# A change to a kernel

A Trainium2 kernel in Tile. Each change is traced through the code before it is run; then its result is given, and at the end why.

## The inputs

From the reference program:

~~~python
D_MODEL = 2048
BATCH = 1
SEQ = 256
DEPTH = 2
CTX_LEN = 256
GRID_W = 64
D_MIX = D_MODEL
D_CONV = D_MIX // 2
D_RET = D_MIX - D_CONV
RET_HEADS = 8
RET_HEAD_DIM = D_RET // RET_HEADS
CONV_WIDTH = 3
CHUNK = 128
D_IN = 4 * D_CONV + 4 * D_RET
ROPE_BASE = 10000.0
RET_DECAY_OFFSET = 5.0
EPS = 1e-6
DEPTH_2 = 1
HEAD_DIM = 128
MIX_WIDTH = D_MODEL
N_HEADS_TOTAL = MIX_WIDTH // HEAD_DIM
N_HEADS_SB = N_HEADS_TOTAL // 2
N_HEADS_DIL = N_HEADS_TOTAL - N_HEADS_SB
SB_WIDTH = N_HEADS_SB * HEAD_DIM
DIL_WIDTH = N_HEADS_DIL * HEAD_DIM
IN_WIDTH = 3 * (SB_WIDTH + DIL_WIDTH)
IN_SPLITS = (SB_WIDTH, 2 * SB_WIDTH, 3 * SB_WIDTH, 3 * SB_WIDTH + DIL_WIDTH, 3 * SB_WIDTH + 2 * DIL_WIDTH)
D_FF = -(-8 * D_MODEL // (3 * 256)) * 256
PLI_DIM = 256
BLOCK = 128
DIL_GROUPS = ((128, 1), (512, 4), (2048, 16))
NUM_BUCKETS = 32
MAX_DISTANCE = 2048
RMS_EPS = 1e-6
_first_inputs = second_inputs
_narrow_inputs = second_inputs
_drawn_inputs = setup_inputs
def setup_inputs(seed=0):
    out = dict(first_inputs(seed))
    for name, value in second_inputs(seed + 1).items():
        if name != "x":
            out[name + "_2"] = value
    return out
def setup_inputs(seed=0):
    import zlib
    import numpy as np
    out = dict(_drawn_inputs(seed))
    spreads = {}
    factors = {}
    for name, (base, spread) in spreads.items():
        noise = np.random.default_rng([zlib.crc32(name.encode()), seed]).standard_normal(out[name].shape)
        drawn = base * np.exp(spread * noise) if base else spread * noise
        out[name] = jnp.asarray(drawn.astype(out[name].dtype))
    for name, factor in factors.items():
        out[name] = (out[name] * factor).astype(out[name].dtype)
    return out
~~~

## The kernel

This version passes the check below. Parts that the changes do not touch are left out, as marked.

~~~python
import math
from contextlib import ExitStack
import numpy as np
import concourse.bass as bass
import concourse.tile as tile
from concourse import mybir
from concourse._compat import with_exitstack
F32 = mybir.dt.float32
F32R = mybir.dt.float32r
BF16 = mybir.dt.bfloat16
AF = mybir.ActivationFunctionType
ALU = mybir.AluOpType
AX = mybir.AxisListType
PSUM = bass.MemoryType.PSUM
DRAM = bass.MemoryType.DRAM
P = 128
D = 2048
KT = D // P
L = 256
DFF = 5632
FT = DFF // P
EPS = 1e-6
NEG = -1e30
PRI = 400
HOT = 1000
HS = 128.0 ** -0.5
PLACE = 224
STEP = 32
CA = {}
CR = {}
CB = {}
def _layout(d, spec):
    o = 0
    for n, w in spec:
        d[n] = (o, o + w)
        o += w
    return o
NCA = _layout(CA, [("ident", 128), ("ones", 128), ("pad", 2), ("nhalf", 8)])
NCR = _layout(CR, [("ropec", 256), ("ropes", 256), ("dabs", 128), ("dsg", 128), ("pos", 8)])
NCB = _layout(CB, [("negtri", 128), ("negones", 128), ("md", 128), ("cmul", 384),
                   ("onehot", 384), ("negm", 384)])
VEC_ROWS = [
# ... lines 43 to 78 left out
    mult = (d >= 0) * ((d <= 128) * 1.0 + (d % 4 == 0) + (d % 16 == 0))
# ... lines 80 to 92 left out
def blocks(w):
    r, n = w.shape
    return w.reshape(r // (2 * P), 2, P, n // 512, 512).transpose(3, 0, 2, 1, 4)
def mod_blocks(w):
    first = w[0, :, :2 * D].reshape(D, 2, 8, 256).transpose(0, 2, 1, 3).reshape(D, 2 * D)
    return np.concatenate([blocks(first), blocks(w[0, :, 2 * D:]), blocks(w[1])])
def features(a):
    t, f = a.shape
    return a.T.reshape(f // P, P, t).transpose(1, 0, 2)
# ... lines 102 to 117 left out
def arrange(v):
    return [
        ("x", features(v["x"][0])), ("ctx", features(v["ctx"][0])), ("vec", vectors(v)),
        ("w_mod", mod_blocks(v["w_mod"])), ("w_in", np.stack([blocks(w) for w in v["w_in"]])),
        ("ret_decay_f", v["ret_decay_f"]), ("ret_decay_b", v["ret_decay_b"]),
        ("w_out", np.stack([blocks(w) for w in v["w_out"]])), ("p", features(v["p_2"][0, 0])),
        ("w_in_2", blocks(v["w_in_2"][0])), ("w_out_2", blocks(v["w_out_2"][0])), ("rel_bias", v["rel_bias_2"]),
        ("w_gate_up", blocks(v["w_gate_up_2"][0])), ("w_down", blocks(v["w_down_2"][0])),
        ("w_pli_gate", blocks(v["w_pli_gate_2"][0])), ("w_pli_proj", blocks(v["w_pli_proj_2"][0]))]
@with_exitstack
def kernel_body(ctx: ExitStack, tc: tile.TileContext, x, cx, vec, w_mod, w_in, ret_decay_f, ret_decay_b,
# ... lines 129 to 133 left out
    def mk(pool, shape, tag, dt=F32, bufs=None):
        uid[0] += 1
        return pool.tile(shape, dt, tag=tag, name=f"{tag}_{uid[0]}", bufs=bufs)
    consts = ctx.enter_context(tc.tile_pool(name="consts", bufs=1))
    wraw = ctx.enter_context(tc.tile_pool(name="wraw", bufs=4))
    wsp = ctx.enter_context(tc.tile_pool(name="wsp", bufs=1))
    rp = ctx.enter_context(tc.tile_pool(name="rp", bufs=1))
    sm = ctx.enter_context(tc.tile_pool(name="sm", bufs=2))
    tb = ctx.enter_context(tc.tile_pool(name="tb", bufs=3))
    dram = ctx.enter_context(tc.tile_pool(name="dram", bufs=1, space=DRAM))
    ctx.enter_context(tc.manual_schedule(engines={mybir.EngineType.PE}))
    psm = ctx.enter_context(tc.tile_pool(name="psm", bufs=5, space=PSUM))
    pss = ctx.enter_context(tc.tile_pool(name="pss", bufs=3, space=PSUM))
    def main_ps():
        return mk(psm, [P, 512], "mm")
    def side_ps():
        return mk(pss, [P, 512], "sd")
    ca = mk(consts, [P, NCA], "ca")
    sqa = [mk(consts, [P, L], f"sqa{s}") for s in range(2)]
    vecs = mk(consts, [P, 3 * P], "vecs")
    nc.scalar.dma_start(out=vecs, in_=vec)
    nc.scalar.dma_start(out=ca, in_=kca)
    def C(name, rows=P):
        a, b = CA[name]
        return ca[:rows, a:b]
    ident, ones = C("ident"), C("ones")
    V = {}
    for g, rows in enumerate(VEC_ROWS):
        o = g * P
        for n, cnt in rows:
            V[n] = vecs[:, o:o + cnt]
            o += cnt
    def hot():
        return tc.high_priority(offset=HOT)
    def rsq(v, n, tag="rq"):
        r = mk(sm, [P, n], tag)
        with hot():
            nc.gpsimd.tensor_tensor(out=r, in0=v, in1=C("nhalf")[:, :n], op=ALU.pow)
        return r
    def mean_eps(ps, n, width):
        v = mk(sm, [P, n], "mv")
        with hot():
            nc.vector.tensor_scalar(out=v, in0=ps, scalar1=1.0 / width, scalar2=EPS, op0=ALU.mult, op1=ALU.add)
        return v
    def tok_sums(accs):
        ps = side_ps()
        for a, acc in enumerate(accs):
            for t in range(2):
                nc.tensor.matmul(ps[:, 2 * a + t:2 * a + t + 1], lhsT=acc[:, t * P:(t + 1) * P],
                                 rhs=ones[:, 0:1], start=True, stop=True)
        return ps[:, :2 * len(accs)]
    def bcast_rows(r, n, tag):
        ps = side_ps()
        for t in range(n):
            dg = mk(sm, [P, P], "dg")
            with hot():
                nc.vector.tensor_scalar(out=dg, in0=ident, scalar1=r[:, t:t + 1], scalar2=None, op0=ALU.mult)
            nc.tensor.matmul(ps[:, t * P:(t + 1) * P], lhsT=ones, rhs=dg, start=True, stop=True)
        o = mk(sm, [P, n * P], tag, bufs=1)
        with hot():
            nc.scalar.copy(out=o, in_=ps[:, :n * P])
        return o
    class Side:
        def __init__(self, act, rate, num=1, den=1, new=False):
            self.new = new
            self.gens, self.act, self.cap, self.rate, self.num, self.den, self.c = [], [], act, rate, num, den, 0
        def step(self):
# ... lines 201 to 204 left out
            for _ in range(self.rate):
                if len(self.act) < self.cap and self.gens:
                    self.act.insert(0 if self.new else len(self.act), self.gens.pop(0))
                if self.act and self.act[0] not in seen:
                    g = self.act.pop(0)
                    try:
                        next(g)
                        self.act.append(g)
                        seen.append(g)
                    except StopIteration:
                        pass
        def drain(self):
            n, self.num, self.den = (self.num, self.den), 1, 1
            while self.gens or self.act:
                self.step()
            self.num, self.den = n
    def pair(pool, n, tag):
        b = mk(pool, [P, 2, n], tag, F32R)
        return b[:, 0, :], b[:, 1, :], b
    pumps = []
    def pump():
        for q in pumps:
            q.step()
    pri = [0]
    turn = [0]
    WB = 3
# ... lines 231 to 238 left out
    def shifted(tag, at):
        b = mk(wsp, [P, 1024 + STEP // 4], tag, F32R)
        return b[:, at // 4:at // 4 + 1024].rearrange("p (a n) -> p a n", a=2)
    def split(raw, nk, width, at):
        ring[0] = (ring[0] + 1) % WB
        hi, lo = (shifted(f"{part}{ring[0]}", at)[:, :nk, :width] for part in ("whi", "wlo"))
        with tc.high_priority(offset=pri[0]):
            nc.scalar.copy(out=hi, in_=raw)
            nc.vector.tensor_tensor(out=lo, in0=raw, in1=hi, op=ALU.subtract)
        return hi, lo
    class Block:
        def __init__(self, w, cols, mov, T, mode, nk, dst=None):
            self.w, self.cols, self.mov, self.T, self.mode, self.nk = w, cols, mov, T, mode, nk
            self.done = 0
            self.dst = dst or self.room
            self.nt = [wd // P if mode == "fm" else T // P for _, wd in cols]
            self.wide = mode == "fm" and T == L
            self.ps = None
        def room(self, n):
            turn[0] = (turn[0] + 1) % KT
            return mk(rp, [P, L], f"b{turn[0]}")
        def load(self, kk, col):
            c0, wd = col
            raw = mk(wraw, [P, 2, 512], "raw")[:, :len(kk), :wd]
            nc.sync.dma_start(out=raw, in_=self.w[c0 // 512, kk[0] // 2][:, :, c0 % 512:c0 % 512 + wd])
            return split(raw, len(kk), wd, 0 if self.wide else STEP)
        def steps(self, kk, ahead=False):
            if self.ps is None:
                self.ps = [[main_ps() for _ in range(n)] for n in self.nt]
            T, d0 = self.T, self.done
            self.done += len(kk)
            whl = [self.load(kk, col) for col in self.cols] if ahead else None
            if ahead:
                yield
            for ci, col in enumerate(self.cols):
                hi, lo = whl[ci] if ahead else self.load(kk, col)
                for n in range(self.nt[ci]):
                    ps = self.ps[ci][n]
                    s = slice(n * P, (n + 1) * P)
                    for a, k in enumerate(kk):
                        xh, xl, xb = self.mov(k)
                        if self.wide:
                            tri = [(hi[:, a, s], xb[:, :, :T]), (lo[:, a, s], xh[:, :T])]
                            o = [ps, ps[:, :T]]
                        elif self.mode == "fm":
                            tri = [(hi[:, a, s], xh[:, :T]), (hi[:, a, s], xl[:, :T]), (lo[:, a, s], xh[:, :T])]
                            o = [ps[:, :T]] * 3
                        else:
                            tri = [(xh[:, s], hi[:, a, :]), (xh[:, s], lo[:, a, :]), (xl[:, s], hi[:, a, :])]
                            o = [ps[:, :col[1]]] * 3
                        for b, (l_, r_) in enumerate(tri):
                            nc.tensor.matmul(o[b], lhsT=l_, rhs=r_, start=d0 + a == 0 and b == 0,
                                             stop=d0 + a == self.nk - 1 and b == len(tri) - 1)
                    if self.wide and self.done == self.nk:
                        f = self.dst(n)
                        with hot():
                            nc.scalar.copy(out=f, in_=ps[:, T:])
                            nc.vector.tensor_tensor(out=f, in0=ps[:, :T], in1=f, op=ALU.add)
                        self.ps[ci][n] = f
                    yield
                if not ahead:
                    pump()
        def unit(self, kk):
            for _ in self.steps(kk):
                pass
        def run(self, korder):
            for a in range(0, len(korder), 2):
                self.unit(korder[a:a + 2])
            return self.ps
    p1 = ExitStack()
    ap_ = p1.enter_context(tc.tile_pool(name="ap", bufs=1, side="right", reuse_waits="tile"))
    big = p1.enter_context(tc.tile_pool(name="big", bufs=1))
    mk(big, [P, 72], "pad")
    t1 = p1.enter_context(tc.tile_pool(name="t1", bufs=1))
    st0 = ExitStack()
    wst = st0.enter_context(tc.tile_pool(name="wst", bufs=3))
    at = None
    cr = mk(t1, [P, NCR], "cr")
    def R_(name):
        a, b = CR[name]
        return cr[:, a:b]
    xr = [None] * KT
    cr_ = [None] * KT
    rb = [None, None]
    xin = []
    for s, src in enumerate((x, cx)):
        for a in range(2):
            tag = ("qT", "kT", "v", "big1")[2 * s + a]
            xi = mk(big if tag == "big1" else t1, [P, 8, L], tag)
            xin.append(xi)
            for b in (0, 4):
                tc.keep_in_program_order(nc.sync.dma_start(out=xi[:, b:b + 4, :],
                                                           in_=src[:, 8 * a + b:8 * a + b + 4, :]))
            for b in range(8):
                (xr, cr_)[s][8 * a + b] = xi[:, b, :]
    s2 = smalls["s2"][:, :2 * KT].rearrange("p (k v) -> p k v", v=2)
    nc.scalar.activation(out=s2[:, :, 0], in_=V["c"], func=AF.Silu)
    nc.scalar.activation(out=s2[:, :, 1], in_=V["cctx"], func=AF.Silu)
    s2w = mk(t1, [P, 4 * KT], "s2w")
    nc.vector.tensor_copy(out=s2w[:, :2 * KT], in_=smalls["s2"][:, :2 * KT])
    nc.vector.memset(s2w[:, 2 * KT:], 0.0)
    def squares(s):
        for g in range(4):
            sq = mk(ap_, [P, 1024], f"a{14 + g % 2}")
            nc.scalar.activation(out=sq, in_=xin[2 * s + g // 2][:, 4 * (g % 2):4 * (g % 2) + 4, :]
                                 .rearrange("p k t -> p (k t)"), func=AF.Square)
            acc = mk(tb, [P, L], "tmp") if g else sqa[s]
            nc.vector.tensor_reduce(out=acc, in_=sq.rearrange("p (k t) -> p t k", k=4), axis=AX.X, op=ALU.add)
            if g:
                nc.vector.tensor_tensor(out=sqa[s], in0=sqa[s], in1=acc, op=ALU.add)
    modc = [[smalls[f"mod{l}{v}"] for v in range(2)] for l in range(2)]
    def mod_bg(todo):
        for l, cols, nv in todo:
            for cb in cols:
                acc = [mk(t1, [P, 512], f"macc{v}") for v in range(nv)]
                for kc in range(0, KT, 2):
                    raw = mk(wraw, [P, 2, 512], "raw")
                    nc.sync.dma_start(out=raw, in_=w_mod[12 * l + cb, kc // 2])
                    for a in range(2):
                        for v in range(nv):
                            sc = s2[:, kc + a, v:v + 1]
                            if kc + a == 0:
                                nc.vector.tensor_scalar(out=acc[v], in0=raw[:, a, :], scalar1=sc,
                                                        scalar2=None, op0=ALU.mult)
                            else:
                                nc.vector.scalar_tensor_tensor(out=acc[v], in0=raw[:, a, :], scalar=sc,
                                                               in1=acc[v], op0=ALU.mult, op1=ALU.add)
                    yield
                for v in range(nv):
                    ps = side_ps()
                    for n in range(4):
                        nc.tensor.transpose(ps[:, n * P:(n + 1) * P], acc[v][:, n * P:(n + 1) * P], ident)
                    col = mk(sm, [P, 4], "mcol")
                    nc.vector.tensor_reduce(out=col, in_=ps.rearrange("p (n t) -> p n t", n=4), axis=AX.X, op=ALU.add)
                    mod_add(l, v, cb * 4, 4, col)
    def mod_add(l, v, t0, n, ps):
        nc.vector.scalar_tensor_tensor(out=modc[l][v][:, t0:t0 + n], in0=ps,
                                       scalar=1.0 if KT <= t0 < 2 * KT else 0.0,
                                       in1=V[f"bm{l}"][:, t0:t0 + n], op0=ALU.add, op1=ALU.add)
    rows = {}
    def mod0_cols(j, weave):
        pr = side_ps()
        for g in range(4):
            raws = []
            for a in range(2):
                raws.append(mk(wst if a else wraw, [P, 2, 512], "raw"))
                nc.sync.dma_start(out=raws[a], in_=w_mod[j, 2 * g + a])
            for q in range(4):
                k = 4 * g + q
                nc.tensor.matmul(pr[32 * q:32 * q + 32, :], lhsT=s2w[:, 2 * k:2 * k + 32], rhs=raws[q // 2][:, q % 2, :],
                                 start=g == 0, stop=g == 3, tile_position=(0, 32 * q))
            if g == 3:
                row = mk(t1, [P, 512], "macc0")
                nc.scalar.copy(out=row, in_=pr)
                rows[j] = row
            weave(j, g)
    def mod0_turn(j):
        ps = side_ps()
        for n in range(4):
            nc.tensor.transpose(ps[:, n * P:(n + 1) * P], rows[j][:, n * P:(n + 1) * P], ident)
        col = mk(sm, [P, 4, 2], "mcol")
        nc.vector.tensor_reduce(out=col, in_=ps.rearrange("p (n q r) -> p n r q", n=4, q=4)[:, :, 0:2, :], axis=AX.X,
                                op=ALU.add)
        for v in range(2):
            for a in range(2):
                mod_add(0, v, a * KT + 2 * j, 2, col[:, 2 * a:2 * a + 2, v])
            m = modc[0][v][:, KT + 2 * j:KT + 2 * j + 2]
            nc.vector.tensor_tensor(out=m, in0=m, in1=V["nw0"][:, 2 * j:2 * j + 2], op=ALU.mult)
    A = [None] * KT
    def put_split(dst, col, src):
        hi, lo = (d[:, col:col + src.shape[-1]] for d in dst[:2])
        nc.scalar.copy(out=hi, in_=src)
        nc.vector.tensor_tensor(out=lo, in0=src, in1=hi, op=ALU.subtract)
    def make_hx(l, k):
        A[k] = pair(ap_, 512, f"a{k}")
        for s, res in enumerate((xr, cr_)):
            sh, sc = modc[l][s][:, k:k + 1], modc[l][s][:, KT + k:KT + k + 1]
            hi, lo = (d[:, s * L:(s + 1) * L] for d in A[k][:2])
            u = mk(tb, [P, L], "tmp")
            nc.vector.scalar_tensor_tensor(out=u, in0=rb[s], scalar=sc, in1=res[k], op0=ALU.mult, op1=ALU.mult)
            nc.scalar.activation(out=hi, in_=u, func=AF.Identity, bias=sh)
            nc.vector.scalar_tensor_tensor(out=lo, in0=u, scalar=sh, in1=hi, op0=ALU.add, op1=ALU.subtract)
    lgt = {}
    def layer_tables(l):
        lg = []
        for d, src in enumerate((ret_decay_f, ret_decay_b)):
            e = mk(t1, [P, 8], f"lg{d}")
            nc.sync.dma_start(out=e, in_=src[l].partition_broadcast(P))
            nc.scalar.activation(out=e, in_=e, func=AF.Exp)
            nc.vector.tensor_scalar(out=e, in0=e, scalar1=-1.0, scalar2=None, op0=ALU.mult)
            lg.append(e)
        lx = mk(t1, [P, 3, 8], "lx")
        for d in range(2):
            nc.vector.tensor_scalar(out=lx[:, d, :], in0=lg[d], scalar1=float(P), scalar2=None, op0=ALU.mult)
        nc.vector.tensor_scalar(out=lx[:, 2, :], in0=lg[1], scalar1=-1.0, scalar2=None, op0=ALU.mult)
        lgt["lx"] = lx
        dec = mk(t1, [P, 4, 2, 8], "dec")
        o = CR["pos"][0]
        for q in range(4):
            for a in range(2):
                nc.vector.tensor_scalar(out=dec[:, q, a, :], in0=lg[q % 2],
                                        scalar1=cr[:, o + 2 * q + a:o + 2 * q + a + 1], scalar2=None,
                                        op0=ALU.mult)
        nc.scalar.activation(out=dec, in_=dec, func=AF.Exp)
        lgt["lg"], lgt["dec"] = lg, dec
    def retention(l, h, qT, kT, v, streams, Y):
        lgf, lgb = (e[:, h:h + 1] for e in lgt["lg"])
        dec = lgt["dec"]
        dm = mk(at, [P, 4, P], "dm")
# ... lines 448 to 456 left out
        nc.gpsimd.affine_select(out=eb, in_=eb, pattern=[[-1, P]], compare_op=ALU.is_ge,
                                fill=0.0, base=0, channel_multiplier=1)
        nc.vector.tensor_tensor(out=dm[:, 0, :], in0=dm[:, 0, :], in1=eb, op=ALU.add)
        nc.vector.tensor_copy(out=dm[:, 3, :], in_=dm[:, 0, :])
        ps = side_ps()
        for t in range(2):
            nc.tensor.transpose(ps[:, t * P:(t + 1) * P], kT[:, L + t * P:L + (t + 1) * P], ident)
        kc = mk(at, [P, 2, P], "kc", bufs=1)
        nc.scalar.copy(out=kc, in_=ps[:, :L].rearrange("p (t e) -> p t e", t=2))
        vw = mk(at, [P, 2, 2, P], "vw", bufs=1)
        for t in range(2):
# ... lines 468 to 470 left out
        yield
        ps = side_ps()
        for t in range(2):
            nc.tensor.matmul(ps[:, :L], lhsT=kc[:, t, :], rhs=vw[:, t].rearrange("p d e -> p (d e)"),
                             start=(t == 0), stop=(t == 1))
        st = mk(at, [P, L], "st")
        nc.scalar.copy(out=st, in_=ps[:, :L])
        yield
        for s in range(streams):
            q0 = s * L
            ps = side_ps()
            for t in range(2):
                nc.tensor.matmul(ps[:, t * L:(t + 1) * L], lhsT=kT[:, q0 + t * P:q0 + (t + 1) * P],
                                 rhs=qT[:, q0:q0 + L], start=True, stop=True)
            sc = mk(at, [P, 512], "sc")
            nc.vector.tensor_tensor(out=sc, in0=ps, in1=dm.rearrange("p a b -> p (a b)"), op=ALU.mult)
            if s == 0:
                pq = side_ps()
                for t in range(2):
                    nc.tensor.matmul(pq[:, t * L:(t + 1) * L], lhsT=qT[:, t * P:(t + 1) * P], rhs=st,
                                     start=True, stop=True)
            yield
            po = side_ps()
            for t in range(2):
                for jt in range(2):
# ... lines 496 to 498 left out
            o = mk(at, [P, 2, P], "o")
            nc.scalar.copy(out=o, in_=po[:, :L].rearrange("p (t e) -> p t e", t=2))
            if s == 0:
                for t in range(2):
                    for d in range(2):
                        nc.vector.scalar_tensor_tensor(out=o[:, t, :], in0=pq[:, t * L + d * P:t * L + (d + 1) * P],
                                                       scalar=dec[:, d, t, h:h + 1], in1=o[:, t, :],
                                                       op0=ALU.mult, op1=ALU.add)
            yield
            mv = mk(sm, [P, 2, 2], "rmv")
            with hot():
                for t in range(2):
                    bs = mk(sm, [P, 6], "bs")
                    nc.vector.bn_stats(out=bs, in_=o[:, t, :])
                    nc.vector.bn_aggr(out=mv[:, t, :], in_=bs)
                ve = mk(sm, [P, 2], "ve")
                nc.vector.tensor_scalar(out=ve, in0=mv[:, :, 1], scalar1=EPS, scalar2=None, op0=ALU.add)
                r = rsq(ve, 2, "rr")
                for t in range(2):
                    nc.vector.tensor_scalar(out=o[:, t, :], in0=o[:, t, :], scalar1=mv[:, t, 0:1],
                                            scalar2=r[:, t:t + 1], op0=ALU.subtract, op1=ALU.mult)
            yield
            pt = side_ps()
            for t in range(2):
                nc.tensor.transpose(pt[:, t * P:(t + 1) * P], o[:, t, :], ident)
            y = mk(rp, [P, L], f"{'ab'[s]}{8 + h}")
            nc.scalar.activation(out=y, in_=pt[:, :L], func=AF.Copy, scale=V[f"gn{l}"][:, h:h + 1])
            Y[s][8 + h] = y
            yield
    def spill(l, streams):
        xs = dram.tile([KT, P, streams * L], F32, tag=f"xs{l}", name=f"xs{l}")
        def go(res):
            for k in range(KT):
                for s in range(streams):
                    nc.sync.dma_start(out=xs[k, :, s * L:(s + 1) * L], in_=res[s][k])
                yield
        dmaq.gens.append(go([list(xr), list(cr_)]))
        return xs
    dmaq = Side(1, 2)
    def layer(l):
        nonlocal at
        streams = 2 if l == 0 else 1
        T = streams * L
        mov = lambda k: A[k]
        ks = list(range(KT))
        wl = w_in[l]
        Y = [[None] * KT, [None] * KT]
        attq = Side(2, 2 - l, new=l == 1)
        pumps.append(attq)
        def col(name, half):
            return {"h": 0, "b": 1024, "c": 2048, "z": 3072, "q": 4096, "k": 5120, "v": 6144, "r": 7168}[name] \
                + 512 * half
        def run(name, half, t, mode="fm", dst=None):
            return Block(wl, [(col(name, half), 512)], mov, t, mode, KT, dst).run(ks)[0]
        def evac(dst, ps, n0, scale, t):
            for n, p_ in enumerate(ps):
                nc.scalar.activation(out=dst[:, n0 + n, :t], in_=p_[:, :t], func=AF.Copy, scale=scale)
        def rope(dst):
            sw = mk(big, [P, 4, L], "big0")
            for b in range(4):
                nc.gpsimd.dma_start(out=sw[32 * b:32 * b + 32], in_=dst[32 * (b ^ 1):32 * (b ^ 1) + 32, :, :L])
            for u, nm in ((dst[:, :, :L], "ropec"), (sw, "ropes")):
                nc.vector.tensor_tensor(out=u, in0=u, in1=R_(nm).unsqueeze(1).broadcast_to([P, 4, L]), op=ALU.mult)
            nc.vector.tensor_tensor(out=dst[:, :, :L], in0=dst[:, :, :L], in1=sw, op=ALU.add)
        def qkv(g):
            nonlocal at
            if l == 0 and g == 0:
                b = Block(wl, [(col("k", 0), 512), (col("q", 0), 256)], mov, T, "fm", KT)
                b.ps = [[main_ps() for _ in range(4)], [main_ps(), side_ps()]]
                line = []
                rinv = []
                def more(n):
                    for _ in range(n if line else 0):
                        next(line[0][0])
                        line[0][1] -= 1
                        if not line[0][1]:
                            line.pop(0)
                def weave(j, g):
                    if j == 0:
                        if g == 1:
                            for s in range(2):
                                rinv.append(rsq(mean_eps(tok_sums([sqa[s]]), 2, D), 2, f"rq{s}"))
                        if g == 2:
                            for s in range(2):
                                rb[s] = bcast_rows(rinv[s], 2, f"rb{s}")
                    else:
                        more((2, 1, 2, 1)[g] if j > 1 else (0, 1, 2, 1)[g])
                    if g == 3:
                        mod0_turn(j)
                        for k in (2 * j, 2 * j + 1):
                            make_hx(l, k)
                        line.append([b.steps([2 * j, 2 * j + 1], True), 6])
                        next(line[-1][0])
                        if j == 5:
                            nc.sync.dma_start(out=cr, in_=kcr)
                for j in range(KT // 2):
                    mod0_cols(j, weave)
                while line:
                    more(1)
                kT, qT = mk(t1, [P, 4, 512], "kT"), mk(t1, [P, 4, T], "qT")
                evac(kT, b.ps[0], 0, HS, 512)
                evac(qT, b.ps[1], 0, 1.0, T)
                st0.close()
                at = p1.enter_context(tc.tile_pool(name="at", bufs=2, reuse_waits="tile"))
                rope(kT)
                pumps.append(modq)
                pumps.append(dmaq)
                pri[0] = PRI
                layer_tables(l)
                evac(qT, Block(wl, [(col("q", 0) + 256, 256)], mov, T, "fm", KT).run(ks)[0], 2, 1.0, T)
                rope(qT)
                ps = run("v", g, 512, "tm")
                v = mk(t1, [P, 4, 512], "v")
                for t in range(4):
                    nc.scalar.copy(out=v[:, t, :], in_=ps[t])
            else:
                kT = mk(t1, [P, 4, 512], "kT")
                if g == 0:
                    b = Block(wl, [(col("k", 0), 512)], mov, 512, "fm", KT)
                    for j in range(KT // 2):
                        for k in (2 * j, 2 * j + 1):
                            with tc.high_priority(offset=PRI):
                                make_hx(l, k)
                        b.unit([2 * j, 2 * j + 1])
                    rest["xs"] = spill(l, streams)
                    layer_tables(l)
                    ps = b.ps[0]
                else:
                    ps = run("k", g, 512)
                evac(kT, ps, 0, HS, 512)
                rope(kT)
                ps = run("v", g, 512, "tm")
                v = mk(t1, [P, 4, 512], "v")
                for t in range(4):
                    nc.scalar.copy(out=v[:, t, :], in_=ps[t])
                qT = mk(t1, [P, 4, T], "qT")
                ps = run("q", g, T, dst=lambda n: qT[:, n, :])
                if l == 0:
                    evac(qT, ps, 0, 1.0, T)
                rope(qT)
            if l == 1:
                attq.gens.append(iter([None] * 2))
            for h in range(4):
                attq.gens.append(retention(l, 4 * g + h, qT[:, h], kT[:, h], v[:, :, h * P:(h + 1) * P],
                                           streams, Y))
        rest = {}
        def conv_hc(g):
            ch = mk(big, [P, 4, 2, L + 2], "big1")
            nc.vector.memset(ch[:, :, :streams, 0:1], 0.0)
            nc.vector.memset(ch[:, :, :streams, L + 1:L + 2], 0.0)
            ps = run("h", g, T, dst=lambda n: ch[:, n, 0, 1:L + 1])
            for n in range(4 if l == 0 else 0):
                nc.scalar.copy(out=ch[:, n, :streams, 1:L + 1], in_=ps[n][:, :T].rearrange("p (s t) -> p s t", t=L))
            ps = run("c", g, T)
            for n in range(4):
                m = ch[:, n, :streams, 1:L + 1]
# ... lines 655 to 657 left out
        def conv_b(g, ch):
            cv = [[None] * 2 for _ in range(4)]
            for n in range(4):
                f = 4 * g + n
                cw = lambda w: V[f"cw{l}"][:, w * 8 + f:w * 8 + f + 1]
                for s in range(streams):
                    y = mk(rp, [P, L], f"{'ab'[s]}{f}")
                    nc.scalar.activation(out=y, in_=ch[:, n, s, 0:L], func=AF.Copy, scale=cw(0))
                    for w in (1, 2):
                        nc.vector.scalar_tensor_tensor(out=y, in0=ch[:, n, s, w:w + L], scalar=cw(w), in1=y,
                                                       op0=ALU.mult, op1=ALU.add)
                    Y[s][f] = y
            ps = run("b", g, T)
            for n in range(4):
                f = 4 * g + n
                for s in range(streams):
                    nc.vector.tensor_tensor(out=Y[s][f], in0=ps[n][:, s * L:(s + 1) * L], in1=Y[s][f], op=ALU.mult)
                    sq_acc(Y[s][f], sqa[s], f == 0)
        def gate_ret(g):
            ps = run("r", g, T)
            while any(Y[s][8 + 4 * g + n] is None for n in range(4) for s in range(streams)):
                attq.step()
            for n in range(4):
                for s in range(streams):
                    y = Y[s][8 + 4 * g + n]
                    z = mk(tb, [P, L], "tmp")
                    nc.scalar.activation(out=z, in_=ps[n][:, s * L:(s + 1) * L], func=AF.Silu)
                    nc.vector.tensor_tensor(out=y, in0=y, in1=z, op=ALU.mult)
        def gate_conv(g, rc):
            ps = run("z", g, T)
            for n in range(4):
                f = 4 * g + n
                for s in range(streams):
                    z = mk(tb, [P, L], "tmp")
                    nc.scalar.activation(out=z, in_=ps[n][:, s * L:(s + 1) * L], func=AF.Silu)
                    nc.vector.tensor_tensor(out=z, in0=z, in1=rc[s], op=ALU.mult)
                    nc.vector.scalar_tensor_tensor(out=Y[s][f], in0=Y[s][f], scalar=V[f"cn{l}"][:, f:f + 1], in1=z,
                                                   op0=ALU.mult, op1=ALU.mult)
# ... lines 696 to 702 left out
        def conv_norm():
            for s in range(streams):
                m = mean_eps(tok_sums([sqa[s]]), 2, 1024)
                yield
                r = rsq(m, 2)
                rc[s] = bcast_rows(r, 2, f"rb{s}")
                yield
        attq.gens.append(conv_norm())
        gate_conv(0, rc)
        attq.drain()
# ... lines 713 to 715 left out
        B = {}
        for j, k in enumerate(korder):
            B[k] = pair(ap_, 512, f"a{j}")
            for s in range(streams):
                put_split(B[k], s * L, Y[s][k])
        dmaq.drain()
        def reload():
            for k in range(KT):
                for s in range(streams):
                    y = mk(rp, [P, L], f"{'ab'[s]}{k}")
                    nc.sync.dma_start(out=y, in_=rest["xs"][k, :, s * L:(s + 1) * L] if l else (x, cx)[s][:, k, :])
                    (xr, cr_)[s][k] = y
                yield
        dmaq.gens.append(reload())
        for cb in range(4):
            if l == 0 and cb == 2:
                next(fill)
            ps = Block(w_out[l], [(cb * 512, 512)], lambda k: B[k], T, "fm", KT).run(korder)[0]
            for n in range(4):
                k = 4 * cb + n
                for s in range(streams):
                    y = (xr, cr_)[s][k]
                    with hot():
                        nc.vector.scalar_tensor_tensor(out=y, in0=ps[n][:, s * L:(s + 1) * L],
                                                       scalar=modc[l][s][:, 2 * KT + k:2 * KT + k + 1], in1=y,
                                                       op0=ALU.mult, op1=ALU.add)
                    if l == 0:
                        with hot():
                            sq_acc(y, sqa[s], k == 0)
                    else:
                        sq_acc(y, sqa[0], k == 0)
                        sq_acc(y, sqa[1], k == 0, V["fn"][:, k:k + 1])
    def sq_acc(src, acc, init, scale=1.0):
        if init:
            nc.scalar.activation(out=acc, in_=src, func=AF.Square, scale=scale)
        else:
            q = mk(tb, [P, L], "tmp")
            nc.scalar.activation(out=q, in_=src, func=AF.Square, scale=scale)
            nc.vector.tensor_tensor(out=acc, in0=acc, in1=q, op=ALU.add)
    zd = dram.tile([L, D], F32, tag="zd", name="zd")
    def pli_proj():
        pin = mk(at, [P, 2, L], "sc")
        nc.gpsimd.dma_start(out=pin, in_=p_2)
        pt = mk(big, [P, 4, L], "big0", F32R)
        for k in range(2):
            put_split((pt[:, 2 * k, :], pt[:, 2 * k + 1, :]), 0, pin[:, k, :])
        yield
        for cb_ in range(4):
            b = Block(w_pli_proj, [(cb_ * 512, 512)], lambda k: (pt[:, 2 * k, :], pt[:, 2 * k + 1, :], None), L, "tm", 2)
            if cb_ == 0:
                b.ps = [[side_ps(), side_ps()]]
            for t, _ in enumerate(b.steps([0, 1])):
                z = mk(at, [P, 512], "sc")
                nc.scalar.copy(out=z, in_=b.ps[0][t])
                nc.gpsimd.dma_start(out=zd[t * P:(t + 1) * P, cb_ * 512:(cb_ + 1) * 512], in_=z)
                yield
    modq = Side(1, 1, 2, 3)
    modq.gens.append(mod_bg([(0, range(8, 12), 2), (1, range(0, 8), 2)]))
    fill = pli_proj()
    squares(0)
# ... lines 776 to 781 left out
    for _ in range(3):
        next(fill)
    with hot():
        m = [mean_eps(tok_sums([sqa[s]]), 2, D) for s in range(2)]
    for _ in range(2):
        next(fill)
    for s in range(2):
        rb[s] = bcast_rows(rsq(m[s], 2), 2, f"rb{s}")
    for _ in fill:
        pass
    modq.num, modq.den = 1, 3
    modq.gens.append(mod_bg([(1, range(8, 12), 1)]))
    layer(1)
    modq.drain()
# ... lines 796 to 798 left out
    hp = p2.enter_context(tc.tile_pool(name="hp", bufs=1, reuse_waits="tile"))
    p3 = ExitStack()
    op_ = p3.enter_context(tc.tile_pool(name="op", bufs=1, reuse_waits="tile"))
    c2 = p3.enter_context(tc.tile_pool(name="c2", bufs=1, reuse_waits="tile"))
    qp = p3.enter_context(tc.tile_pool(name="qp", bufs=2, reuse_waits="tile"))
    a2 = p3.enter_context(tc.tile_pool(name="a2", bufs=4, reuse_waits="tile"))
    def scaled_split(dst, src, col):
        hi, lo = dst[:2]
        nc.scalar.activation(out=hi, in_=src, func=AF.Copy, scale=col)
        nc.vector.scalar_tensor_tensor(out=lo, in0=src, scalar=col, in1=hi, op0=ALU.mult, op1=ALU.subtract)
    def hl(pool, tag):
        return pair(pool, L, tag)
    fl = mk(hp, [P, KT], "fl")
    ss8 = mk(hp, [P, 2, 4], "ss8")
# ... lines 813 to 815 left out
    H = [hl(hp, f"h{k}") for k in range(KT)]
    with hot():
        for k in range(KT):
            scaled_split(H[k], xr[k], fl[:, k:k + 1])
    cb = mk(c2, [P, NCB], "cb")
    nc.sync.dma_start(out=cb, in_=kcb)
    def B_(name, rows=P):
        u, v = CB[name]
        return cb[:rows, u:v]
# ... lines 825 to 827 left out
    def prologue():
        for _ in range(4):
            yield
        sums = tok_sums(sqa)
        r1 = rsq(mean_eps(sums[:, 0:2], 2, D), 2)
        with hot():
            m2 = mk(sm, [P, 2], "mv2")
            nc.vector.tensor_scalar(out=m2, in0=sums[:, 2:4], scalar1=1.0 / D, scalar2=None, op0=ALU.mult)
            for _ in range(2):
                nc.vector.tensor_tensor(out=m2, in0=m2, in1=r1, op=ALU.mult)
            nc.vector.tensor_scalar(out=m2, in0=m2, scalar1=EPS, scalar2=None, op0=ALU.add)
            nc.vector.tensor_tensor(out=r12, in0=rsq(m2, 2, "rq2"), in1=r1, op=ALU.mult)
        yield
        yield
        rbs[12] = bcast_rows(r12, 2, "rb1")
        rbs[1] = bcast_rows(r1, 2, "rb0")
        for k in range(KT):
            nc.vector.scalar_tensor_tensor(out=xr[k], in0=xr[k], scalar=V["fn"][:, k:k + 1], in1=rbs[1],
# ... lines 846 to 848 left out
        nc.gpsimd.dma_start(out=rel, in_=rel_bias)
        ps = side_ps()
        nc.tensor.matmul(ps[:8, :384], lhsT=rel, rhs=B_("onehot", 32), start=True, stop=True)
        bv = mk(c2, [8, 384], "bv")
        nc.vector.tensor_tensor(out=bv, in0=ps[:8, :384], in1=B_("negm", 8), op=ALU.add)
        bvd = dram.tile([8, 384], F32, tag="bvd", name="bvd")
        nc.gpsimd.dma_start(out=bvd, in_=bv)
        bvx = dram.tile([8, P, 384], F32, tag="bvx", name="bvx")
# ... lines 857 to 860 left out
    O = [None] * KT
    def head_out(po, f, h):
        ss = mk(a2, [P, 2], "hss")
        for t in range(2):
            jk = mk(a2, [P, P], "jk", bufs=1)
            nc.scalar.activation(out=jk, in_=po[:, t * P:(t + 1) * P], func=AF.Square,
                                 scale=1.0 if f is None else f[:, t:t + 1], accum_out=ss[:, t:t + 1])
        r = rsq(mean_eps(ss, 2, P), 2)
# ... lines 869 to 880 left out
    def diag2(u):
        return u.rearrange("p (b t) -> p b t", t=P)[:, 0:3:2, :]
    def stick(h, qT, kT, n, vh):
        ps = side_ps()
        nc.tensor.matmul(ps[:, :L], lhsT=kT[:, :P], rhs=qT, start=True, stop=True)
# ... lines 886 to 914 left out
        yield from head_out(po, None, h)
    def dilated(h, qT, kT, n, vh):
        ps = side_ps()
        nc.tensor.matmul(ps[:, :L], lhsT=qT[:, P:], rhs=kT, start=True, stop=True)
# ... lines 919 to 937 left out
        nc.scalar.copy(out=pT, in_=pt[:, :384])
# ... lines 939 to 951 left out
    ks = list(range(KT))
    mov = lambda k: H[k]
# ... lines 954 to 970 left out
    F = {}
    def project(w, mov, korder, split_at):
        for cbs in ((0, 1), (2,), (3,)):
            b = Block(w, [(cb_ * 512, 512) for cb_ in cbs], mov, L, "tm", len(korder))
# ... lines 975 to 1027 left out
    def x_stats(b):
        for k in range(KT):
            sq_acc(xr[k], sqa[0], k == 0)
        b.run(ks[:4])
        m = mean_eps(tok_sums(sqa[:1]), 2, D)
        b.run(ks[4:8])
        return rsq(m, 2)
    sideq.cap, sideq.rate = 4, 2
    project(w_out_2, lambda k: O[k], [0, 1, 2, 3, 8, 9, 10, 11, 4, 5, 6, 7, 12, 13, 14, 15], 12)
    def gate(j):
        return Block(w_gate_up, [(j * 512, 512)], mov, L, "fm", KT)
    def up(j):
        return Block(w_gate_up, [(DFF + j * 512, 512)], mov, L, "fm", KT)
# ... lines 1041 to 1048 left out
    fp = p4.enter_context(tc.tile_pool(name="fp", bufs=1, reuse_waits="tile"))
    G = [hl(fp, f"f{f}") for f in range(FT)]
# ... lines 1051 to 1056 left out
        ps = (second.ps if j == 0 else up(j).run(ks))[0]
# ... lines 1058 to 1065 left out
    pp = p5.enter_context(tc.tile_pool(name="pp", bufs=2, reuse_waits="tile"))
# ... lines 1067 to 1070 left out
    def x_rows(k):
        ps = side_ps()
        for t in range(2):
            for a in range(2):
                nc.tensor.transpose(ps[:, t * L + a * P:t * L + (a + 1) * P], xr[k + a][:, t * P:(t + 1) * P], ident)
        nc.scalar.copy(out=xt[:, :, k * P:(k + 2) * P], in_=ps.rearrange("p (t c) -> p t c", t=2))
# ... lines 1077 to 1080 left out
    def last_out(b):
        c0, wd = b.cols[0]
        for t in range(2):
            for c_ in range(0, wd, L):
                s = slice(c0 + c_, c0 + c_ + L)
                g = mk(pp, [P, L], "g", bufs=4)
                with hot():
                    nc.scalar.activation(out=g, in_=b.ps[0][t][:, c_:c_ + L], func=AF.Sigmoid, scale=rp2[:, t:t + 1])
                    nc.vector.tensor_tensor(out=g, in0=g, in1=z[:, t, s], op=ALU.mult)
                    nc.vector.tensor_tensor(out=g, in0=g, in1=xt[:, t, s], op=ALU.add)
                nc.sync.dma_start(out=out[t * P:(t + 1) * P, s], in_=g)
# ... lines 1092 to 1097 left out
_OUTS = [((1, 256, 2048), "float32")]
def kernel(**inputs):
# ... lines 1100 to 1108 left out
    for name, a in items:
        a = _np.ascontiguousarray(a)
        arrays[f"in_{name}_dram"] = a
        args.append(nc.dram_tensor(f"in_{name}_dram", a.shape, _mybir.dt.from_np(a.dtype), kind="ExternalInput").ap())
    for i, (shape, dtype) in enumerate(_OUTS):
        dt = _mybir.dt.from_np(_np.dtype(dtype))
        args.append(nc.dram_tensor(f"out_{i}_dram", shape, dt, kind="ExternalOutput").ap())
# ... lines 1116 to 1121 left out
~~~

## The check

Each version is built for the chip and then run in the instruction-level simulator with its race detector on. The run must end, and the outputs must be finite and agree with the reference within bounds. A version can fail by a data race, a semaphore race, a deadlock, NaN or inf, wrong values, a read of memory that it has not written, or a refusal by the build. The simulator fills memory that was never written with NaN and refuses most reads of bytes that still belong to an earlier tile. Tile gives a tile its slot at its first write; tiles of one tag take their slots in the order in which the code first writes them, while other ready work may be reordered; a deadlock over slots is found when the kernel is built.

## Change 1, to the kernel above

~~~diff
--- before.py
+++ after.py
@@ -320,6 +320,7 @@
     xr = [None] * KT
     cr_ = [None] * KT
     rb = [None, None]
+    rin = [None, None]
     xin = []
     for s, src in enumerate((x, cx)):
         for a in range(2):
@@ -338,14 +339,19 @@
     nc.vector.tensor_copy(out=s2w[:, :2 * KT], in_=smalls["s2"][:, :2 * KT])
     nc.vector.memset(s2w[:, 2 * KT:], 0.0)
     def squares(s):
+        ps = [main_ps() for _ in range(2)]
         for g in range(4):
-            sq = mk(ap_, [P, 1024], f"a{14 + g % 2}")
-            nc.scalar.activation(out=sq, in_=xin[2 * s + g // 2][:, 4 * (g % 2):4 * (g % 2) + 4, :]
-                                 .rearrange("p k t -> p (k t)"), func=AF.Square)
-            acc = mk(tb, [P, L], "tmp") if g else sqa[s]
-            nc.vector.tensor_reduce(out=acc, in_=sq.rearrange("p (k t) -> p t k", k=4), axis=AX.X, op=ALU.add)
-            if g:
-                nc.vector.tensor_tensor(out=sqa[s], in0=sqa[s], in1=acc, op=ALU.add)
+            sq = mk(ap_, [P, 4, L], f"a{8 + 4 * s + g}")
+            nc.scalar.activation(out=sq, in_=xin[2 * s + g // 2][:, 4 * (g % 2):4 * (g % 2) + 4, :], func=AF.Square)
+            for k in range(4):
+                for t in range(2):
+                    nc.tensor.matmul(ps[t][:, 0:1], lhsT=sq[:, k, t * P:(t + 1) * P], rhs=ones[:, 0:1],
+                                     start=g + k == 0, stop=g + k == 6)
+        v = mk(sm, [P, 2], "mv")
+        for t in range(2):
+            nc.vector.tensor_scalar(out=v[:, t:t + 1], in0=ps[t][:, 0:1], scalar1=1.0 / D, scalar2=EPS, op0=ALU.mult,
+                                    op1=ALU.add)
+        rin[s] = rsq(v, 2, f"rq{s}")
     modc = [[smalls[f"mod{l}{v}"] for v in range(2)] for l in range(2)]
     def mod_bg(todo):
         for l, cols, nv in todo:
@@ -381,7 +387,8 @@
         for g in range(4):
             raws = []
             for a in range(2):
-                raws.append(mk(wst if a else wraw, [P, 2, 512], "raw"))
+                pool, tag = ((wst, "raw"), (wraw, "raw"), (big, "big0"))[(0, 1, 0, 2, 0, 1, 0, 1)[2 * g + a]]
+                raws.append(mk(pool, [P, 2, 512], tag))
                 nc.sync.dma_start(out=raws[a], in_=w_mod[j, 2 * g + a])
             for q in range(4):
                 k = 4 * g + q
@@ -389,7 +396,8 @@
                                  start=g == 0, stop=g == 3, tile_position=(0, 32 * q))
             if g == 3:
                 row = mk(t1, [P, 512], "macc0")
-                nc.scalar.copy(out=row, in_=pr)
+                with hot():
+                    nc.scalar.copy(out=row, in_=pr)
                 rows[j] = row
             weave(j, g)
     def mod0_turn(j):
@@ -566,7 +574,6 @@
                 b = Block(wl, [(col("k", 0), 512), (col("q", 0), 256)], mov, T, "fm", KT)
                 b.ps = [[main_ps() for _ in range(4)], [main_ps(), side_ps()]]
                 line = []
-                rinv = []
                 def more(n):
                     for _ in range(n if line else 0):
                         next(line[0][0])
@@ -574,25 +581,25 @@
                         if not line[0][1]:
                             line.pop(0)
                 def weave(j, g):
-                    if j == 0:
-                        if g == 1:
-                            for s in range(2):
-                                rinv.append(rsq(mean_eps(tok_sums([sqa[s]]), 2, D), 2, f"rq{s}"))
-                        if g == 2:
-                            for s in range(2):
-                                rb[s] = bcast_rows(rinv[s], 2, f"rb{s}")
-                    else:
+                    if j == 0 and g in (1, 2):
+                        rb[g - 1] = bcast_rows(rin[g - 1], 2, f"rb{g - 1}")
+                    if j > 0:
                         more((2, 1, 2, 1)[g] if j > 1 else (0, 1, 2, 1)[g])
                     if g == 3:
-                        mod0_turn(j)
-                        for k in (2 * j, 2 * j + 1):
-                            make_hx(l, k)
                         line.append([b.steps([2 * j, 2 * j + 1], True), 6])
                         next(line[-1][0])
+                        with hot():
+                            mod0_turn(j)
+                            for k in (2 * j, 2 * j + 1):
+                                make_hx(l, k)
                         if j == 5:
                             nc.sync.dma_start(out=cr, in_=kcr)
                 for j in range(KT // 2):
                     mod0_cols(j, weave)
+                more(2)
+                q2 = Block(wl, [(col("q", 0) + 256, 256)], mov, T, "fm", KT)
+                q2.ps = [[side_ps(), side_ps()]]
+                q2.run(ks[:4])
                 while line:
                     more(1)
                 kT, qT = mk(t1, [P, 4, 512], "kT"), mk(t1, [P, 4, T], "qT")
@@ -605,7 +612,7 @@
                 pumps.append(dmaq)
                 pri[0] = PRI
                 layer_tables(l)
-                evac(qT, Block(wl, [(col("q", 0) + 256, 256)], mov, T, "fm", KT).run(ks)[0], 2, 1.0, T)
+                evac(qT, q2.run(ks[4:])[0], 2, 1.0, T)
                 rope(qT)
                 ps = run("v", g, 512, "tm")
                 v = mk(t1, [P, 4, 512], "v")
~~~

### Trace

1. The hunks, in order.
   - `rin` is a new Python list.
   - `squares` now writes [P,4,L] tiles in tags a8 to a15, uses two `main_ps` banks per stream, and ends in `rin[s]`.
   - `mod0_cols` spreads its raw tiles over `wst`, `wraw` and `big0`. The row copy becomes hot.
   - `weave` loses the `tok_sums` path and broadcasts `rin`. At g == 3 the block's loads now come before `mod0_turn` and `make_hx`.
   - After the j loop come `more(2)`, a new block `q2` on two side banks, and `q2.run(ks[:4])`. Only then does `while line: more(1)` run.
   - The q evacuation uses `q2.run(ks[4:])`.

2. `squares` arithmetic. `start=g + k == 0` holds only at g=0, k=0, and `stop=g + k == 6` only at g=3, k=3. Sixteen matmuls therefore accumulate into column 0 of each bank. Each t has its own bank, so one start cannot clear the other's has_written bits, which the Trainium skill's PSUM page says are cleared over a whole bank. The operands are F32 [128,128] and [128,1], and the sum over partitions and k gives the token's square sum. `v` has both columns written before `rsq` reads it on GpSimd, from SBUF. This closes.

3. Does anyone still need the old `sqa` written by `squares`? Its printed reader there was `rinv`, which is removed. The later `sq_acc(Y[s][f], sqa[s], f == 0)` starts afresh with `init`. Tags a8 to a15 hold 4 × 256 × 4 = 4096 bytes, and `pair(ap_, 512, ...)` holds 2 × 512 × 4 = 4096 bytes, so nothing grows. A[8] first needs its slot at j=4, after the `squares` matmuls. The call of `squares(1)` falls in left-out lines.

4. PSUM slots. `squares` uses mm tiles that its own `tensor_scalar` reads release, before the five of `b.ps` are written. `pss` has three slots. `b.ps` holds one, and `q2.ps` takes two once the turn and row tiles have been read. From `q2.run(ks[:4])` to the evacuation of `b`, the only hook is `pump()`. `pumps` then holds only `attq`, whose generators are appended later. No fourth side tile appears in the printed lines there.

5. Raw tiles. The index tuple gives wst, wraw; wst, big0; wst, wraw; wst, wraw, each with shape [P,2,512]. `big0` is 4096 bytes, as in `rope`. The matmuls of the same g read them, so each slot's release is earlier in program order than its reuse. At g == 3, moving the load ahead of `make_hx` is harmless to `mov`: the first `next` stops at `if ahead: yield`, before `self.mov(k)`.

6. The weight ring is next. `split` does `ring[0] = (ring[0] + 1) % WB` with `WB = 3`, and takes tags `whi{ring}` and `wlo{ring}` in `wsp`, whose `bufs=1`. Load number m and load m+3 therefore share one slot. Each j makes two loads (column sets 512 and 256): m = 2j and 2j+1, counted from j=0.

7. First trips of `line`. Each entry starts at 6: four n for column set 0, then two for set 1.
   - j=0 appends 6.
   - j=1 spends 0+1+2+1 = 4, leaving j=0 with 2, then appends 6.
   - j=2 spends 2+1+2+1 = 6: two of j=0 and four of j=1.

   So before the loads of j, set 0 of j-1 has been issued. Example at j=2: m=4 reuses the slot of m=1 (j=0, set 1, issued), and m=5 reuses that of m=2 (j=1, set 0, issued). The ring fits exactly.

8. Last trip. At j=7 six are spent: two of j=5 and four of j=6. j=6 keeps 2 and j=7 enters with 6. Its loads are m=14 and m=15. The added `more(2)` issues the last two n of j=6, which finishes m=13. m=14 and m=15 are loaded, and none of their matmuls has been issued.

9. `q2.run(ks[:4])` makes two units, each with one load because `cols` has one entry.
   - Unit [0,1]: m=16, the slot of m=13, whose readers are already issued. This is fine.
   - Unit [2,3]: m=17, the slot of m=14. That tile is `hi, lo` of j=7, set 0, and its readers come only in `while line: more(1)`, after `q2.run(ks[:4])` returns.

10. Could PE take the j=7 matmuls first? Besides their loaded weights, m=14 and m=15, they need only A[14], A[15] and `b.ps`. But `tc.manual_schedule(engines={mybir.EngineType.PE})` puts PE outside the scheduler's ordering, so its stream is the written one. The matmuls of q2's second unit stand before those of j=7, set 0. The cycle is:
    - q2's matmuls at k=2 wait for `nc.scalar.copy(out=hi, in_=raw)` of m=17;
    - that copy waits for the release of m=14's `whi` slot;
    - that release waits for matmuls queued behind q2's on PE.

    Priority on ACT or DVE does not change this, and no other slot exists for the tag.

11. Could left-out lines change the count? Lines 231 to 238 after `WB = 3` are hidden. The printed `split` is called only from the printed `load`, and the distance from m=14 to m=17 is three whatever the starting ring value. The `at` offset only shifts the view inside the same tag.

12. The remaining hunk is sound in itself. `q2.run(ks[4:])` continues with `done` = 4, so `start` is not repeated and `stop` falls at k=15. Both q2 banks are separate from those of `b`.

13. Weighing: the new squares sums and the raw-tile rotation close. The weight ring does not: the second q2 load needs a slot that only later PE instructions free, on every schedule that keeps PE order. The forecast is a slot deadlock, found while the kernel is built and before any value is computed.

Verdict before the run: it deadlocks (chance of passing: 5 in 100).

### Result

The version deadlocked.

~~~text
DeadlockException: Deadlock detected!
Tile lg0_1471_8416 (needed by I-8417, InstDMACopy from kernel.py::434) is waiting for a slot of tag 'lg0' of pool 't1' (bufs=1); all of that tag's slots are held by lg0_257_1222.
Tile lg1_1472_8420 (needed by I-8421, InstDMACopy from kernel.py::434) is waiting for a slot of tag 'lg1' of pool 't1' (bufs=1); all of that tag's slots are held by lg1_258_1226.
Tile whi0_252_1150 (needed by I-1152, InstTensorCopy from kernel.py::246) is waiting for a slot of tag 'whi0' of pool 'wsp' (bufs=1); all of that tag's slots are held by whi0_233_1075.
Tile whi1_262_1246 (needed by I-1248, InstTensorCopy from kernel.py::246) is waiting for a slot of tag 'whi1' of pool 'wsp' (bufs=1); all of that tag's slots are held by whi1_236_1081.
Tile big1_769_4316 (needed by I-4317, InstMemset from kernel.py::654) is waiting for a slot of tag 'big1' of pool 'big' (bufs=1); all of that tag's slots are held by big1_326_1685.
Tile dm_436_2284 (needed by I-2285, InstActivation from kernel.py::457) is waiting for a slot of tag 'dm' of pool 'at' (bufs=2); all of that tag's slots are held by dm_334_1722, dm_344_1782.
Tile raw_277_1330 (needed by I-1331, InstDMACopy from kernel.py::263) is waiting for a slot of tag 'raw' of pool 'wraw' (bufs=4); all of that tag's slots are held by raw_251_1148, raw_261_1244, raw_270_1288, raw_274_1312.
If the tiles on a line above must be live at the same time, raise bufs= for their tag or give some of them another tag.
  line 1123, in kernel: with _tile.TileContext(nc) as tc:
~~~

## Trying a fix

Steps 9 and 10 found this fault: `whi0_252_1150` is m=17, q2's second unit, and `whi0_233_1075` is m=14. The line `q2.run(ks[:4])` sets it off. Only one unit may precede the drain of `line`; the other must follow, without lengthening the ring.

~~~diff
--- before.py
+++ after.py
@@ -600,5 +600,5 @@
                 q2 = Block(wl, [(col("q", 0) + 256, 256)], mov, T, "fm", KT)
                 q2.ps = [[side_ps(), side_ps()]]
-                q2.run(ks[:4])
+                q2.run(ks[:2])
                 while line:
                     more(1)
@@ -613,5 +613,5 @@
                 pri[0] = PRI
                 layer_tables(l)
-                evac(qT, q2.run(ks[4:])[0], 2, 1.0, T)
+                evac(qT, q2.run(ks[2:])[0], 2, 1.0, T)
                 rope(qT)
                 ps = run("v", g, 512, "tm")
~~~

Load m=16 takes the slot of m=13, whose readers `more(2)` has issued; m=17 now comes after all matmuls of j=7. With `done` at 2, k=0 starts and k=15 stops each q2 bank once. The later run makes seven units and pumps, too few for `mod_bg` to reach its side tiles, and b's side bank is free by then. What remains is a fault behind the deadlock, such as one in left-out lines; that seems unlikely. Chance of passing: 88 in 100.

The patched version passed the check.

The run confirms that no slot deadlock or other fault is left for the check; the patched version was not run on a chip. The patch cures the fault. It gives up q2's unit at k=2 and 3 ahead of the matmuls of j=7. The try's "Only one unit may precede the drain of `line`; the other must follow" is too strong: after a `more(4)`, which issues set 0 of j=7, load 17 would have its slot.

## Why change 1 failed

The deciding rule comes from the code: with `WB = 3` and `bufs=1`, load m+3 needs the slot of load m, so every matmul that reads m must stand in the PE stream before the first that reads m+3. Before the change, `while line` ran out before the next block made a load, and that order protected these lines.

On a chip. The build stops while the instructions are being ordered, so no program exists and nothing reaches a chip.

The trace in hindsight. Step 9 decided it and step 10 closed the cycle; both hold. The counts of steps 7 and 8 recompute: 4 steps spent at j=1, 6 at each later j, 2 left of j=6, and 6 for j=7.

Step 10 rests on `manual_schedule` keeping the written PE order, inferred from the code; the reported wait agrees. Step 11 left the hidden ring start open, and any start gives the distance of three. Step 3 left the place of `squares(1)` open. The patched version keeps the new `squares`, the raw rotation and the side banks, and it passed, so no fault showed there in the simulator, though no run tested those hunks alone.

To carry over. When a block is started ahead of pending prefetched ones that share a ring of weight slots, count the loads between each prefetch and the matmuls that read it, in written PE order. With three slots of one buffer each, the load three places later must not be needed by a matmul written before the last of those readers.
